# A change to a kernel

A Trainium2 kernel in raw Bass. Each change is traced through the code before it is run; then its result is given, and at the end why.

## The inputs

From the reference program:

~~~python
D_MODEL = 2048
BATCH = 1
SEQ = 256
DEPTH = 2
N_HEADS_MLA = 8
QK_NOPE_DIM = 128
QK_ROPE_DIM = 64
V_HEAD_DIM = 128
Q_LORA_RANK = 512
KV_LORA_RANK = 256
D_MLA = N_HEADS_MLA * V_HEAD_DIM
ROPE_THETA = 10000.0
Q_BLOCK = 128
POOL_WINDOWS = (2, 4, 8, 16)
N_POOL_GROUPS = 4
POOL_GROUP_DIM = 128
D_POOL = N_POOL_GROUPS * POOL_GROUP_DIM
N_CONV_HEADS = 4
CONV_HEAD_DIM = 128
D_CONV = N_CONV_HEADS * CONV_HEAD_DIM
CONV_WIDTH = 3
D_MIX = D_MLA + D_POOL + D_CONV
SPLIT_SIZES = (Q_LORA_RANK, KV_LORA_RANK, QK_ROPE_DIM, D_MLA, D_POOL, D_POOL, D_CONV, D_CONV, D_CONV, D_CONV)
D_IN_PROJ = sum(SPLIT_SIZES)
LN_EPS = 1e-5
RMS_EPS = 1e-6
DEEPNORM_ALPHA = (2 * DEPTH) ** 0.25
DEEPNORM_BETA = (8 * DEPTH) ** -0.25
DEPTH_2 = 1
HEAD_DIM = D_MODEL // 16
FOX_HEADS = 6
SWA_HEADS = 6
SWA_KV_HEADS = 2
MEM_HEADS = 4
MEM_LEN = 256
WINDOW = 128
D_FF = 5632
EPS = 1e-6
NEG_INF = -1e30
FOX_W = FOX_HEADS * HEAD_DIM
SWA_Q_W = SWA_HEADS * HEAD_DIM
MEM_W = MEM_HEADS * HEAD_DIM
def setup_inputs(seed=0):
    out = dict(first_inputs(seed))
    for name, value in second_inputs(seed + 1).items():
        if name != "x":
            out[name + "_2"] = value
    return out
def setup_inputs(seed=0):
    import zlib
    import numpy as np
    out = dict(_drawn_inputs(seed))
    spreads = {}
    factors = {'emb_ln_g': 4.604,
     'emb_ln_b': 4.037,
     'q_norm_g': 8.0,
     'kv_norm_g': 8.0,
     'pool_scale': 3.94,
     'b_out': 18.048,
     'ln_g': 3.582,
     'ln_b': 2.944,
     'ffn1_norm_2': 6.46,
     'mix_norm_2': 6.278,
     'mem_norm_2': 8.0,
     'fox_q_gain_2': 8.0,
     'fox_k_gain_2': 8.0,
     'swa_q_gain_2': 8.0,
     'swa_k_gain_2': 8.0,
     'swa_sinks_2': 31.352,
     'mem_q_gain_2': 8.0,
     'mem_k_gain_2': 8.0,
     'ffn2_norm_2': 7.394}
    for name, (base, spread) in spreads.items():
        noise = np.random.default_rng([zlib.crc32(name.encode()), seed]).standard_normal(out[name].shape)
        drawn = base * np.exp(spread * noise) if base else spread * noise
        out[name] = __import__('jax').numpy.asarray(drawn.astype(out[name].dtype))
    for name, factor in factors.items():
        out[name] = (out[name] * factor).astype(out[name].dtype)
    return out
~~~

## The kernel

This version passes the check below. Parts that the changes do not touch are left out, as marked.

~~~python
from contextlib import ExitStack
import numpy as np
import concourse.bass as bass
from concourse import mybir
F32 = mybir.dt.float32
F32R = mybir.dt.float32r
I32 = mybir.dt.int32
ALU = mybir.AluOpType
ACT = mybir.ActivationFunctionType
AX = mybir.AxisListType
P = 128
D = 2048
S = 256
KT = D // P
TB = S // P
DEPTH = 2
HEADS = 8
ROPE = 64
QLAT, KVLAT = 512, 256
KQ, KKV = QLAT // P, KVLAT // P
GROUPS = 4
# ... lines 22 to 45 left out
for _name, _width in (
        ("emb_g", KT), ("emb_b", KT), ("ffn1_g", KT), ("mix_g", KT), ("mem_g", KT), ("ffn2_g", KT),
        ("ln_g", DEPTH * KT), ("ln_b", DEPTH * KT), ("b_out", DEPTH * KT),
        ("q_g", DEPTH * KQ), ("kv_g", DEPTH * KKV), ("pool_s", DEPTH * GROUPS), ("conv", DEPTH * 3 * GROUPS),
# ... lines 50 to 54 left out
class Region:
    def __init__(self, name, slabs, pieces, tiles, groups):
        self.name, self.n, self.pieces, self.tiles, self.groups = name, slabs, pieces, tiles, groups
        self.blocks = sum(pieces)
def plan():
    regions = []
    for layer in range(DEPTH):
# ... lines 62 to 69 stand in the diff
            regions += [Region("nat0", 4, (8, 8), TB, 2), Region("heads", 24, (8, 8), 6 * TB, 2),
                        Region("nat1", 4, (8, 8), TB, 2), Region("mixout", KT, (8, 8), KT, 2)]
        for c in range(CHUNKS):
            regions += [Region(f"up{part}{c}", 2 * CT, (8, 8), 2 * CT, 2),
                        Region(f"down{part}{c}", 2 * KT, (6, 5), KT, 2)]
    s = t = g = pairs = lows = 0
    used = {}
    for r in regions:
# ... lines 78 to 84 stand in the diff
                                      ("pool", "pool"), ("mem", "natural"), ("nat", "natural"), ("heads", "natural"),
                                      ("out", "natural"))
                       if r.name.startswith(n)), "tile")
        r.layer = int(r.name[-1]) if r.name[-1].isdigit() else 0
        r.array = {"in_": "w_in", "uq": "w_uq", "uk": "w_uk", "uv": "w_uv", "pool": "w_pool", "out": "w_out",
                   "mem": "w_mem", "nat": "w_nat", "heads": "w_heads", "mixout": "w_mixout",
                   "up1": "w_up1", "up2": "w_up2", "down1": "w_down1", "down2": "w_down2"}[
                       next(n for n in ("in_", "uq", "uk", "uv", "pool", "out", "mem", "nat", "heads",
# ... lines 93 to 95 left out
        r.looped = r.name.startswith(("up", "down")) and r.name != "down11"
        r.first = 4 if r.name in ("up10", "up20") else 0
        if r.looped:
            assert r.s0 % 4 == 0 and r.t0 % 2 == 0
        r.pair0 = pairs
        if r.name.startswith("up"):
# ... lines 102 to 104 left out
REGIONS = plan()
REG = {r.name: r for r in REGIONS}
# ... lines 107 to 120 left out
NORMS = ("emb", "ln0", "ln1", "ffn1", "mix", "ffn2")
N_OF = {n: i for i, n in enumerate(NORMS)}
LAYER_NORMS = ("emb", "ln0", "ln1")
SPLIT_NORMS = ("emb", "ln0", "ln1", "mix", "ffn2")
SQUARE_NORMS = ("ffn1", "mix", "ffn2")
GAIN_OF = {"mix": ("mix_g", "down11"), "ffn2": ("ffn2_g", "mixout")}
# ... lines 127 to 129 left out
FILL = {"mem0": "ln0", "mem1": "ln1"}
# ... lines 131 to 133 left out
def head_steps(put, n, slot, last):
    put(slot, "scores", n)
    put(slot + 1, "exps", n)
    put(slot + 2, "turn", n)
    put(last, "mixv", n)
MLA_ALL = DEPTH * HEADS
SWA0, FOX0 = 4, 10
PAIRS = ["mem_q", "mem_q", "swa_k", "swa_q", "swa_q", "swa_q", "fox_k", "fox_q", "fox_k", "fox_q", "fox_k", "fox_q"]
MIX_ORDER = [(2, 0, 1, 3)] * DEPTH + [(0, 1, 2, 3)]
# ... lines 143 to 150 stand in the diff
    if layer == 0:
        put(2, "tables")
        put(13, "memory_squares", 0)
        put(14, "memory_squares", 1)
        put(15, "memory_scale")
    put(8, "lat_square", layer)
    put(9, "lat_scale", layer)
    put(10, "lat_split", layer)
# ... lines 159 to 165 stand in the diff
        put(24 + 2 * g, "pool", layer, g)
        put(25 + 2 * g, "silu", layer, 8 + g, 9 + g)
        put(33 + 4 * g, "silu", layer, 12 + g, 13 + g)
        put(35 + 4 * g, "conv", layer, g)
    for slot, c in zip((44, 45, 46), MIX_ORDER[layer]):
        put(slot, "mix_split", layer, c)
    ln = f"ln{layer}"
    put(48 + 4, "shift", ln)
    put(48 + 5, "moments", ln, 0)
    put(48 + 8, "moments", ln, 1)
    put(48 + 12, "moments", ln, 2)
    for n in range(4):
        put(48 + 10 + n, "memory", 8 * layer + 2 * n, 8 * layer + 2 * n + 2)
    put(3, "row", layer)
    for c in range(4):
        put(4 + c, "residual", layer, c)
    return steps
def mix_steps():
    steps = {}
    def put(slot, *step):
        where = (("nat0", slot) if slot < 4 else ("heads", slot - 4) if slot < 28 else ("nat1", slot - 28)
                 if slot < 32 else ("after", slot - 32))
        steps.setdefault(where, []).append(step)
# ... lines 189 to 205 left out
    for half in range(2):
# ... lines 207 to 223 left out
def build(nc, t):
    with ExitStack() as ctx:
# ... lines 226 to 243 left out
        KB = 1024
# ... lines 245 to 258 left out
        pooled = at("pooled", [P, GROUPS, 2 * S], F32R, work + 8 * KB)
# ... lines 260 to 265 left out
        mix = at("mix", [P, KT, S], F32, work + 46 * KB)
# ... lines 267 to 270 left out
        lowsum = at("lowsum", [P, 2, S], F32)
# ... lines 272 to 274 left out
        gate = at("gate", [P, S], F32)
        silu_g = at("silu_g", [P, S], F32)
        up = at("up", [P, S], F32)
        prod = at("prod", [P, S], F32)
# ... lines 279 to 306 left out
        acc = [bank(f"acc{i}", [P, 2 * S]) for i in range(2)]
        score = [bank(f"score{i}", [P, TB, S]) for i in range(2)]
# ... lines 309 to 318 left out
        products = sem("products")
        low_ready = sem("low_ready")
        stored = sem("stored")
# ... lines 322 to 347 left out
        gated = sem("gated")
# ... lines 349 to 361 left out
        mix_final, mix_h, mix_l = sem("mix_final"), sem("mix_h"), sem("mix_l")
# ... lines 363 to 371 left out
        def walk(eng, slot, between, chain=None):
            for name in ORDER:
                r = REG[name]
                between(name)
                if r.looped:
                    first = r.first
# ... lines 378 to 405 left out
        def wait_slot_free(eng, r, k, i, piece):
            v = free_after(r, k, i, piece)
            if v is not None:
                eng.wait_ge(products, v)
# ... lines 410 to 432 left out
        def chunk_there(eng, ln, c, b):
            eng.wait_ge(stored, REG["out" + ln[2:]].t0 + TB * c + b + 1)
# ... lines 435 to 446 left out
        def tiles_done(r, k, i):
            T = r.t0
# ... lines 449 to 464 left out
        def natural_groups(r, tile):
            before = 0
            for name in ORDER:
                if name == r.name:
                    return before + tile // TB + 1
                before += REG[name].tiles // TB if REG[name].kind == "natural" else 0
# ... lines 471 to 475 left out
        def natural_dest(r, tile):
            if r.name == "heads":
                return heads_in(tile % TB)[:, :]
            if r.name[:3] == "mem":
                return (memv, stage)[tile // TB][:, tile % TB, :]
            dest = {"nat0": v_nat, "nat1": v_nat}.get(r.name, v_mla)
            c = tile // TB if r.name != "nat1" else 1
            return dest[:, tile % TB, 512 * c:512 * (c + 1)]
        def tile_dest(r, tile):
            if r.name[:4] == "in_a":
                return lat[:, tile, :] if tile < 8 else mix[:, tile - 8, :]
            if r.kind == "uq":
                return q[:, tile, :]
            if r.kind == "uk":
# ... lines 490 to 497 stand in the diff
            if n < MLA_ALL:
                h = n % HEADS
# ... lines 500 to 519 left out
        def pair_of(p):
            return feat[:, 2 * p:2 * p + 2, :], PAIRS[p]
        def halves_of(a):
# ... lines 523 to 534 stand in the diff
        @block.sync
        def _(eng):
            cut = AT["upto"][0]
# ... lines 538 to 540 left out
            def slot(r, k, i):
# ... lines 542 to 547 left out
                if r.name[:4] == "in_b" and k == 1:
                    eng.wait_ge(stored, REG[f"uk{r.layer}"].t0)
# ... lines 550 to 557 left out
                if r.name[:3] == "out" and k == 8:
                    eng.wait_ge(stored, r.t0 + TB)
                    eng.dma_start(mem_b[:, :, S:2 * S], t["mem"][:, 8 * r.layer:8 * r.layer + 8, :])\
                        .then_inc(mem_in[r.layer], 16)
                if r.name[:4] == "in_a" and k == 5:
                    if r.layer:
                        eng.wait_ge(products, r.g0)
# ... lines 565 to 569 left out
            def between(name):
                if name == "end":
                    cuts = (0, 8, 12, 14, 15, KT)
                    for lo, hi in zip(cuts, cuts[1:]):
                        eng.wait_ge(stored, REGIONS[-1].t0 + hi)
                        eng.dma_start(t["out"][:, lo:hi, :], x[:, lo:hi, :]).then_inc(out_done, 16)
                    eng.wait_ge(out_done, 16 * (len(cuts) - 1))
            walk(eng, slot, between)
# ... lines 578 to 590 stand in the diff
                return last
            def slot(r, k, i):
                steps = steps_at(r, k, i)
# ... lines 594 to 598 left out
                        do(*step)
                s = r.s0 + k
                pos_ = s % SPLIT
# ... lines 602 to 610 stand in the diff
                if r.name in TOGETHER and k == 1:
                    return
                if r.name in TOGETHER and k == 0:
                    banks = bank_free(0, 4), bank_free(1, 4)
                    for b in range(KT):
# ... lines 616 to 621 left out
                        for n in range(2):
                            last = product(banks[n], high[:, (s + n) % SPLIT, at_], low[:, (s + n) % SPLIT, at_],
                                           xs[:, b, :], b == 0, b == KT - 1)
                            if n:
                                if b == KT - 1:
                                    last.then_inc(products, 2)
                            elif b % 8 == 7:
                                last.then_inc(products, 1)
                elif r.kind == "tile":
                    a = bank_free(k, 4)
                    for b in range(KT):
# ... lines 633 to 642 left out
                        last = product(a, *hl(b), in_mix(r)[:, b, :], b == 0, b == KT - 1)
                        if b % 8 == 7:
                            last.then_inc(products, 1)
# ... lines 646 to 652 stand in the diff
                        last = product(a, *hl(b), hidden[:, HALF * half + b, :], half == 0 and b == 0,
                                       half == 1 and b == HALF - 1)
                        if b in (r.pieces[0] - 1, HALF - 1):
                            last.then_inc(products, 1)
                elif r.kind in ("uq", "uk"):
                    eng.wait_ge(lat_ready, r.layer + 1)
                    per, src = (KQ, 0) if r.kind == "uq" else (KKV, KQ)
                    for m in range(r.groups):
                        a = bank_free(k * r.groups + m, 0)
                        for b in range(per):
                            if m * per + b in (0, r.pieces[0]):
                                piece_ready(int(m * per + b > 0))
                            last = product(a, *hl(m * per + b), lats[:, src + b, :], b == 0, b == per - 1)
                        last.then_inc(products, 1)
                elif r.kind == "pool":
# ... lines 668 to 676 stand in the diff
                    for b in range(TB):
                        a = bank_free(TB * k + b, 0)
                        for c in range(KKV):
# ... lines 680 to 682 left out
                        last.then_inc(products, 1)
                else:
                    q_ = k % r.per
                    for piece in range(2):
                        for step in halfway if piece else []:
                            do(*step)
                        if r.name in FILL and k >= 2:
                            turn_chunk(FILL[r.name], 2 * (k - 2) + piece)
# ... lines 691 to 697 stand in the diff
                                at_ = kt
                                if b == 0 and r.name == "nat0":
                                    wait_split(eng, "mix", kt)
                                if b == 0 and r.name[:3] == "mem":
                                    eng.wait_ge(mem_l, 8 * r.layer + kt + 1)
                                if r.name[:3] == "out":
                                    at_ = 4 * MIX_ORDER[r.layer][q_] + c
# ... lines 705 to 710 left out
                        last.then_inc(products, 1)
            def do(kind, *a):
# ... lines 713 to 719 left out
                elif kind == "memory_feature":
                    half = a[0]
# ... lines 722 to 729 left out
                elif kind == "feature":
                    c, half = a
# ... lines 732 to 734 left out
                    if c or half:
                        eng.wait_ge(pair_done, 2 + 2 * c + half)
# ... lines 737 to 741 left out
                elif kind == "forget":
                    for kt in (KT - 2, KT - 1):
                        wait_split(eng, "mix", kt)
                    eng.wait_ge(variance, N_OF["mix"] + 1)
# ... lines 746 to 773 left out
                elif kind == "scores":
# ... lines 775 to 778 left out
                    if what == "mla":
                        layer = n // HEADS
                        eng.wait_ge(stored, REG[f"in_b{layer}"].t0)
                        eng.wait_ge(roped, 2 * layer + 2)
                    else:
                        eng.wait_ge(stored, REG["heads"].t0)
# ... lines 785 to 800 left out
                elif kind == "mixv":
# ... lines 802 to 806 left out
                    if what == "fox" and h >= 2:
                        eng.wait_ge(stored, REG["mixout"].t0)
# ... lines 809 to 844 left out
        def _(eng):
            def split_high(piece, r, k, i):
# ... lines 847 to 849 left out
                wait_slot_free(eng, r, k, i, piece)
                eng.activation(high[:, s % SPLIT, piece * 8 * P:(8 * piece + n) * P],
                               raw[:, s % RAW, at_:at_ + n * P], ACT.Copy).then_inc((highs_a, highs_b)[piece], 1)
            def slot(r, k, i):
# ... lines 854 to 863 left out
                done = tiles_done(r, k, i)
                early = early_of(r, done)
                for nth, (tile, per, prod_, pper) in enumerate(done + [(None,) * 4]):
                    if nxt and nth == early:
                        split_high(0, *nxt)
                    if tile is None:
                        break
                    T = r.t0 + tile
# ... lines 872 to 881 stand in the diff
                            eng.wait_ge(late_gate, pair + 1)
                            if pair:
                                eng.wait_ge(hidden_done, pair)
                            eng.activation(silu_g[:, :], gate[:, :], ACT.Silu).then_inc(silu_done, 1)
                    elif r.name[:2] == "up" and k % 2 == 0:
                        pair = r.pair0 + k // 2
                        eng.wait_ge(stored, val(T + 1, per, i))
                        if i is not None or pair:
                            eng.wait_ge(hidden_done, val(pair, 2, i))
                        eng.activation(silu_g[:, :], gate[:, :], ACT.Silu).then_inc(silu_done, 1)
                if nxt and early < 0:
                    split_high(0, *nxt)
            def natural_out(r, k, tile, prod_):
                if r.quiet:
                    return
                T, b = r.t0 + tile, tile % TB
                if r.kind == "natural" and b == 0:
                    eng.wait_ge(first_half, natural_groups(r, tile))
                else:
                    eng.wait_ge(products, prod_)
                wait_staged(eng, r, tile)
                scale = 1.0
                if r.name[:3] == "nat" or r.name == "heads":
                    eng.wait_ge(token_scale, 1)
                    scale = token[:, 2, b:b + 1]
# ... lines 907 to 913 stand in the diff
                eng.wait_ge(variance, N_OF[name] + 1)
                if name == "mix":
                    eng.activation(token[:, 1, :], token[:, 0, :], ACT.Sqrt).then_inc(root, 1)
# ... lines 917 to 931 left out
            def layer_norm(name, fill):
                n, r = LAYER_NORMS.index(name), REG[AFTER_NORM[name]]
# ... lines 934 to 956 left out
                for j in range(KT // 2):
# ... lines 958 to 965 left out
                    from_ = [turn_banks[j % 4][:, m * S:(m + 1) * S] for m in range(2)]
                    if j % 2 == 0:
# ... lines 968 to 970 left out
                        for m in range(2):
                            kt = tile_in_bank(name, j, m)
                            eng.activation(affine_to(name, j, m), from_[m], ACT.Identity, bias=p_(b, o_ + kt),
                                           scale=p_(g, o_ + kt)).then_inc(embedded, 1)
                        continue
                    if name == "ln1":
                        for kt in range(2 * j - 2, 2 * j + 2):
# ... lines 978 to 981 left out
                            eng.activation(xs[:, kt, 0:S], x[:, kt, :], ACT.Copy, scale=p_("ffn1_g", kt)).then_inc(split_h, 1)
                        continue
                    eng.wait_ge(embedded, KT // 2 * n + j + 1)
                    eng.activation(xs[:, 2 * j - 2:2 * j, 0:S], halves_of(affine[(j - 1) % 4]), ACT.Copy).then_inc(split_h, 2)
                    eng.wait_ge(embedded_v, KT // 2 * n + j + 1)
                    eng.activation(xs[:, 2 * j:2 * j + 2, 0:S], halves_of(affine[j % 4]), ACT.Copy).then_inc(split_h, 2)
# ... lines 988 to 1004 left out
            def do(kind, *a):
# ... lines 1006 to 1014 left out
                elif kind == "memory":
                    for n in range(*a):
                        src, to, gain, there = memory_tile(n)
                        eng.wait_ge(there, 16)
                        eng.activation(to[:, 0:S], src, ACT.Copy, scale=gain).then_inc(mem_h, 1)
# ... lines 1020 to 1029 left out
                elif kind == "memory_normed":
                    eng.wait_ge(stored, REG["mem1"].t0 + 2 * TB)
# ... lines 1032 to 1037 left out
                elif kind == "memory_feature":
                    half = a[0]
                    eng.wait_ge(mem_turned, half + 1)
# ... lines 1041 to 1046 left out
                elif kind == "gain":
                    name, kt = a
                    gain, source = GAIN_OF[name]
                    eng.wait_ge(stored, REG[source].t0 + kt + 1)
                    if kt == 0:
                        eng.wait_ge(products, REG[source].g0)
                    eng.activation(xs[:, kt, 0:S], x[:, kt, :], ACT.Copy, scale=p_(gain, kt)).then_inc(split_h, 1)
                elif kind == "lat_square":
                    eng.wait_ge(stored, REG[f"in_a{a[0]}"].t0 + KQ + KKV)
# ... lines 1056 to 1060 left out
                elif kind == "silu":
                    layer, lo, hi = a
                    eng.wait_ge(stored, gate_stored(layer, hi - 1))
                    eng.activation(mix[:, lo:hi, :], mix[:, lo:hi, :], ACT.Silu).then_inc(gated, 1)
                elif kind == "normed":
# ... lines 1066 to 1068 left out
                    for b in range(TB):
                        eng.wait_ge(stored, REG["heads"].t0 + TB * c + b + 1)
# ... lines 1071 to 1076 left out
                elif kind == "feature":
                    c, half = a
                    pair, gain = pair_of(2 * c + half)
                    eng.wait_ge(head_turned, 2 * c + half + 1)
                    eng.activation(flat(pair), sums[:, :], ACT.Copy, scale=p_(gain)).then_inc(pair_done, 1)
# ... lines 1082 to 1098 left out
                elif kind == "turn":
# ... lines 1100 to 1104 left out
                    if head_spec(n)[0] == "mem":
                        eng.activation(flat(out_), flat(turn_ps[:, :, :]), ACT.Copy).then_inc(turned_s, 1)
                    else:
                        eng.activation(out_[:, 0, :], turn_ps[:, 0, :], ACT.Copy)
                        eng.activation(out_[:, 1, P:S], turn_ps[:, 1, P:S], ACT.Copy).then_inc(turned_s, 1)
                elif kind == "mix_split":
                    layer, c = a
                    at_ = MIX_ORDER[layer].index(c)
# ... lines 1113 to 1123 stand in the diff
            def between(name):
                for step in after_steps(name):
                    do(*step)
# ... lines 1127 to 1136 left out
        def _(eng):
            chain = Chain(eng, dve_order)
            step_ = chain.step
            def split_low(piece, r, k, i):
                s = r.s0 + k
                n, at_ = r.pieces[piece], piece * r.pieces[0] * P
                w = slice(piece * 8 * P, (8 * piece + n) * P)
                eng.wait_ge((highs_a, highs_b)[piece], val(s + 1, 4, i))
                eng.tensor_tensor(low[:, s % SPLIT, w], raw[:, s % RAW, at_:at_ + n * P], high[:, s % SPLIT, w].bitcast(F32),
                                  ALU.subtract).then_inc((lows_a, lows_b)[piece], 1)
            def slot(r, k, i):
# ... lines 1148 to 1157 left out
                done = tiles_done(r, k, i)
                early = early_of(r, done)
                for nth, (tile, per, prod_, pper) in enumerate(done):
                    if nxt and nth == early:
                        split_low(0, *nxt)
                    store(r, k, i, tile, per)
                if nxt and not 0 <= early < len(done):
# ... lines 1165 to 1172 stand in the diff
                else:
                    eng.wait_ge(first_half, natural_groups(r, tile))
                def done(ins, and_wait=False):
                    ins.then_inc(stored, 1)
                    if and_wait:
                        eng.wait_ge(stored, val(T + 1, per, i))
                if r.name[:3] == "out":
                    b, w = tile % TB, slice(512 * (tile // TB), 512 * (tile // TB + 1))
                    done(eng.tensor_tensor(z[:, b, w], acc[T % 2][:, :], x_tok[:, b, w], ALU.add))
                elif r.kind in ("natural", "uv"):
                    b = tile % TB
                    if r.name == "mem1" and tile >= TB:
                        done(eng.tensor_tensor(stage[:, b, :], acc[T % 2][:, :], stage[:, b, :], ALU.add))
                        return
                    if r.name == "mem1":
                        done(eng.scalar_tensor_tensor(out=memv[:, b, :], in0=acc[T % 2][:, :], scalar=mem_inv[:, 8 + b:9 + b],
# ... lines 1189 to 1195 stand in the diff
                        done(eng.tensor_scalar(to, from_, mem_inv[:, 8 + b:9 + b], None, ALU.mult))
                    else:
                        done(eng.tensor_copy(to, from_))
                elif r.name == "up10" and i is None and k < LATE:
                    done(eng.tensor_tensor(late[k], first, second, ALU.add), True)
                    for pair in range(LATE // 2) if k == LATE - 1 else []:
                        eng.tensor_tensor(gate[:, :], late[2 * pair], factor[:, :], ALU.mult).then_inc(late_gate, 1)
                        step_(eng.tensor_tensor(up[:, :], late[2 * pair + 1], factor[:, :], ALU.mult))
                        eng.wait_ge(silu_done, pair + 1)
                        step_(eng.tensor_tensor(hidden[:, pair, 0:S], silu_g[:, :], up[:, :], ALU.mult))
                        step_(eng.tensor_tensor(prod[:, :], silu_g[:, :], up[:, :], ALU.mult))
                        eng.tensor_tensor(hidden[:, pair, S:2 * S], prod[:, :], hidden[:, pair, 0:S].bitcast(F32),
                                          ALU.subtract).then_inc(hidden_done, 1)
                        eng.wait_ge(hidden_done, pair + 1)
                elif r.name[:2] == "up":
                    out_ = gate if k % 2 == 0 else up
                    step_(eng.tensor_tensor(out_[:, :], first, second, ALU.add))
                    done(eng.tensor_tensor(out_[:, :], out_[:, :], factor[:, :], ALU.mult), True)
# ... lines 1214 to 1217 left out
                    step_(eng.tensor_tensor(hidden[:, hid, 0:S], silu_g[:, :], up[:, :], ALU.mult))
                    step_(eng.tensor_tensor(prod[:, :], silu_g[:, :], up[:, :], ALU.mult))
                    eng.tensor_tensor(hidden[:, hid, S:2 * S], prod[:, :], hidden[:, hid, 0:S].bitcast(F32),
                                      ALU.subtract).then_inc(hidden_done, 1)
                    eng.wait_ge(hidden_done, val(r.pair0 + k // 2 + 1, 2, i))
                elif r.kind == "down":
                    xt = x[:, val(tile, per, i), :]
                    step_(eng.scalar_tensor_tensor(out=xt, in0=first, scalar=0.5, in1=xt, op0=ALU.mult, op1=ALU.add))
                    done(eng.tensor_tensor(xt, xt, second, ALU.add), r.name == "down11")
                    if r.name == "down11":
                        add_squares("mix", late_moment, late_moment[:, 0:S], xt, tile == KT - 1)
                elif r.name == "mixout":
                    xt = x[:, tile, :]
                    step_(eng.tensor_tensor(xt, first, xt, ALU.add))
# ... lines 1232 to 1248 stand in the diff
                if count:
                    ins.then_inc(mix_final, 1)
                    eng.wait_ge(mix_final, count)
                else:
                    step_(ins)
# ... lines 1254 to 1308 left out
            def do(kind, *a):
# ... lines 1310 to 1314 left out
                elif kind == "memory":
                    for n in range(*a):
                        src, to, gain, _ = memory_tile(n)
# ... lines 1318 to 1346 left out
                elif kind == "residual":
                    layer, c = a
                    w = slice(512 * c, 512 * (c + 1))
                    for b in range(TB):
                        ins = eng.scalar_tensor_tensor(out=x_tok[:, b, w], in0=z[:, b, w], scalar=ALPHA, in1=rows[:, 0, w],
                                                       op0=ALU.mult, op1=ALU.mult)
                    step_(ins)
                    for b in range(TB):
                        ins = eng.tensor_tensor(x_tok[:, b, w], x_tok[:, b, w], rows[:, 1, w], ALU.add)
# ... lines 1356 to 1388 left out
                elif kind == "rope_k":
                    layer = a[0]
                    eng.wait_ge(tables, 1)
                    eng.wait_ge(stored, REG[f"in_a{layer}"].t0 + 8)
# ... lines 1393 to 1396 left out
                    eng.wait_ge(swapped, 64 * (layer + 1))
                    rotate(q[:, HEADS:, :], rope_b[:, :, :], *wide, q[:, HEADS:, :], rope_b[:, :, :], 2 * layer + 2)
                elif kind == "conv":
# ... lines 1400 to 1406 stand in the diff
                    for back in (1, 2):
                        step_(eng.scalar_tensor_tensor(out=y[:, back:S], in0=u[:, 0:S - back], scalar=tap(2 - back),
                                                       in1=y[:, back:S], op0=ALU.mult, op1=ALU.add))
                    eng.wait_ge(gated, gates_done(layer, 12 + g))
                    step_(eng.tensor_tensor(mix[:, 12 + g, :], mix[:, 12 + g, :], y, ALU.mult))
                elif kind == "pool":
# ... lines 1413 to 1415 left out
                    eng.wait_ge(stored, REG[f"in_b{layer}"].t0 + 2 * g + 1)
# ... lines 1417 to 1431 left out
                    eng.wait_ge(pool_ready, GROUPS * layer + g + 1)
# ... lines 1433 to 1443 left out
                elif kind == "forget":
                    eng.wait_ge(logits, 1)
                    step_(eng.tensor_copy(prod[0:FOX, :], sums[0:FOX, S:2 * S]))
                    eng.tensor_tensor(up[0:FOX, :], sums[0:FOX, 0:S], prod[0:FOX, :], ALU.add).then_inc(logit_rows, 1)
# ... lines 1448 to 1482 left out
                elif kind == "mixv":
# ... lines 1484 to 1490 left out
                    else:
                        eng.tensor_copy(mix[:, dest, :], head_ps[n % 2][:, 0:S]).then_inc(head_out, 1)
            def shifted_scores(n):
# ... lines 1494 to 1500 left out
                if what == "fox":
                    eng.wait_ge(decay_done, FOX)
                    for b in range(TB):
                        w = keys_seen(what, b)
                        ins = eng.scalar_tensor_tensor(out=pr[:, b, 0:w], in0=sc[:, b, 0:w], scalar=cum[:, b, h:h + 1],
# ... lines 1506 to 1508 left out
                for b in range(TB):
                    w = keys_seen(what, b)
                    to, from_ = pr[:, b, 0:w], sc[:, b, 0:w]
                    if what == "mla":
                        ins = eng.scalar_tensor_tensor(out=to, in0=from_, scalar=MLA_SCALE, in1=causal[:, b, 0:w],
# ... lines 1514 to 1516 left out
                    elif what == "fox":
                        ins = eng.tensor_tensor(to, to, causal[:, b, 0:w], ALU.add)
                    else:
                        ins = eng.scalar_tensor_tensor(out=to, in0=dist[:, b, 0:w], scalar=-slope, in1=from_,
# ... lines 1521 to 1665 left out
        self.eng, self.sem, self.n, self.i, self.per = eng, sem, 0, None, 0
# ... lines 1667 to 1687 left out
def layout(inp):
# ... lines 1689 to 1693 left out
    half = ROPE // 2
    first = [arange(QLAT + KVLAT), starts["kr"] + arange(P) % ROPE, starts["kr"] + (arange(P) + half) % ROPE,
# ... lines 1696 to 1703 left out
    uq = [_tiles(a["w_uq"][l], np.concatenate([nope] + rope)) for l in range(DEPTH)]
# ... lines 1705 to 1713 left out
    for part in ("1", "2"):
        up = np.stack([_tiles(a[f"ffn{part}_{n}_2"][0]) for n in ("gate", "up")], 1)
# ... lines 1716 to 1766 left out
~~~

## The check

Each version is built for the chip and then run in the instruction-level simulator with its race detector on. The run must end, and the outputs must be finite and agree with the reference within bounds. A version can fail by a data race, a semaphore race, a deadlock, NaN or inf, wrong values, a read of memory that it has not written, or a refusal by the build. The simulator fills memory that was never written with NaN and refuses most reads of bytes that still belong to an earlier tile.

## Change 1, to the kernel above

~~~diff
--- before.py
+++ after.py
@@ -62,8 +62,9 @@
         regions += [
             Region(f"in_a{layer}", 16, (8, 8), 16, 2), Region(f"uq{layer}", 4, (4, 8), 12, 3),
             Region(f"uk{layer}", 1, (8, 8), 8, 8), Region(f"uv{layer}", 2, (4, 4), 2 * TB, 2),
-            Region(f"in_b{layer}", 8, (8, 8), 8, 2), Region(f"pool{layer}", 1, (2, 2), 4, 4),
-            Region(f"in_c{layer}", 16, (8, 8), 16, 2),
+            Region(f"in_b{layer}", 8, (8, 8), 8, 2),
+            Region(f"in_c{layer}", 2, (8, 8), 2, 2), Region(f"pool{layer}", 1, (2, 2), 4, 4),
+            Region(f"in_d{layer}", 14, (8, 8), 14, 2),
             Region(f"out{layer}", KT, (8, 8), 4 * TB, 2), Region(f"mem{layer}", 4, (8, 8), 2 * TB, 2)]
     for part in (1, 2):
         if part == 2:
@@ -78,7 +79,7 @@
         r.s0, r.t0, r.g0 = s, t, g
         s, t, g = s + r.n, t + r.tiles, g + r.n * r.groups
         r.l0 = lows
-        r.quiet = r.name[:3] == "out" or r.name == "mem1"
+        r.quiet = r.name[:3] == "out" or r.name == "mem1" or r.name[:4] == "pool"
         lows += 0 if r.quiet else r.tiles
         r.per = 2 if r.name[:3] == "mem" else 4
         r.kind = next((k for n, k in (("up", "tile"), ("down", "down"), ("uq", "uq"), ("uk", "uk"), ("uv", "uv"),
@@ -143,8 +144,8 @@
 def layer_steps(layer):
     steps = {}
     def put(slot, *step):
-        for name, first in (("in_a", 0), ("uq", 16), ("uk", 20), ("uv", 21), ("in_b", 23), ("pool", 31),
-                            ("in_c", 32), ("out", 48)):
+        for name, first in (("in_a", 0), ("uq", 16), ("uk", 20), ("uv", 21), ("in_b", 23), ("in_c", 31),
+                            ("pool", 33), ("in_d", 34), ("out", 48)):
             r = REG[f"{name}{layer}"]
             if first <= slot < first + r.n:
                 steps.setdefault((r.name, slot - first), []).append(step)
@@ -159,7 +160,7 @@
     put(11, "rope_k", layer)
     put(23, "rope_q", layer)
     put(13, "silu", layer, 0, 4)
-    put(17, "silu", layer, 4, 8)
+    put(24, "silu", layer, 4, 8)
     for h, slot in enumerate((24, 26, 28, 32, 34, 36, 38, 40)):
         head_steps(put, layer * HEADS + h, slot, slot + 3)
     for g in range(GROUPS):
@@ -490,8 +491,8 @@
                 return kn[:, tile, :]
             if r.name[:4] == "in_b":
                 return branch[:, 3, :] if tile % 2 == 0 else mix[:, 8 + tile // 2, :]
-            if r.name[:4] == "in_c":
-                g, e = tile // 4, tile % 4
+            if r.name[:4] in ("in_c", "in_d"):
+                g, e = (tile + 2 * (r.name[:4] == "in_d")) // 4, (tile + 2 * (r.name[:4] == "in_d")) % 4
                 return mix[:, 12 + g, :] if e == 0 else branch[:, e - 1, :]
             raise AssertionError(r.name)
         def head_spec(n):
@@ -523,12 +524,24 @@
             return a[:, :].rearrange("p (b s) -> p b s", b=2)
         def flat(a):
             return a.rearrange("p b s -> p (b s)")
+        def pool_bank(r, g):
+            return acc[(r.t0 + g // 2) % 2][:, S * (g % 2):S * (g % 2) + S]
+        def conv_tile(layer, n):
+            return REG[f"in_c{layer}"].t0 + n if n < 2 else REG[f"in_d{layer}"].t0 + n - 2
+        def four_banks(r):
+            return r.kind in ("uq", "uk", "uv")
+        def acc_of(r, T):
+            if four_banks(r):
+                return (acc[0][:, :], acc[1][:, :], flat(score[0][:, :, :]), flat(score[1][:, :, :]))[T % 4]
+            return acc[T % 2][:, :]
+        def lowsum_of(r, T):
+            return (prod, up)[T % 2][:, :] if four_banks(r) and T % 4 >= 2 else lowsum[:, T % 2, :]
         def gate_stored(layer, tile):
             if tile < 8:
                 return REG[f"in_a{layer}"].t0 + 8 + tile + 1
             if tile < 12:
                 return REG[f"in_b{layer}"].t0 + 2 * (tile - 8) + 2
-            return REG[f"in_c{layer}"].t0 + 4 * (tile - 12) + 1
+            return conv_tile(layer, 4 * (tile - 12)) + 1
         def gates_done(layer, tile):
             return 10 * layer + (tile // 4 + 1 if tile < 8 else tile - 5)
         block = ctx.enter_context(nc.Block())
@@ -578,13 +591,13 @@
         @block.tensor
         def _(eng):
             def product(bank_, hi, lo, moving, start, stop):
-                eng.matmul(bank_[:, :], hi, moving, start=start, stop=False)
+                eng.matmul(bank_, hi, moving, start=start, stop=False)
                 return eng.matmul(bank_[:, S:2 * S], lo, moving[:, 0:S], start=False, stop=stop)
             def product_natural(bank_, still, hi, lo, b, start, stop):
                 xh, xl = still[:, b * P:(b + 1) * P], still[:, S + b * P:S + (b + 1) * P]
-                eng.matmul(bank_[:, :], xh, hi, start=start, stop=False)
-                eng.matmul(bank_[:, :], xl, hi, start=False, stop=False)
-                return eng.matmul(bank_[:, :], xh, lo, start=False, stop=stop)
+                eng.matmul(bank_, xh, hi, start=start, stop=False)
+                eng.matmul(bank_, xl, hi, start=False, stop=False)
+                return eng.matmul(bank_, xh, lo, start=False, stop=stop)
             def sum_over_features(out, tiles):
                 for n, a in enumerate(tiles):
                     last = eng.matmul(out, ones, a, start=(n == 0), stop=(n == len(tiles) - 1))
@@ -602,9 +615,11 @@
                 def piece_ready(piece):
                     eng.wait_ge((lows_a, lows_b)[piece], val(s + 1, 4, i))
                 def bank_free(tile, per):
-                    if r.t0 + tile >= 2:
+                    if four_banks(r):
+                        eng.wait_ge(stored, max(r.t0 + tile - 3, REG[f"in_a{r.layer}"].t0 + 15 + (r.t0 + tile) % 2))
+                    elif r.t0 + tile >= 2:
                         eng.wait_ge(stored, val(r.t0 + tile - 1, per, i))
-                    return acc[(r.t0 + tile) % 2]
+                    return acc_of(r, r.t0 + tile)
                 def hl(b):
                     b += (8 - r.pieces[0]) * (b >= r.pieces[0])
                     return high[:, pos_, b * P:(b + 1) * P], low[:, pos_, b * P:(b + 1) * P]
@@ -646,7 +661,7 @@
                 elif r.kind == "down":
                     half = k % 2
                     eng.wait_ge(hidden_done, r.hidden0 + HALF * (half + 1))
-                    a = bank_free(k // 2, 2) if not half else acc[(r.t0 + k // 2) % 2]
+                    a = bank_free(k // 2, 2) if not half else acc_of(r, r.t0 + k // 2)
                     for b in range(HALF):
                         if b in (0, r.pieces[0]):
                             piece_ready(int(b > 0))
@@ -668,9 +683,14 @@
                     piece_ready(0)
                     piece_ready(1)
                     for g in range(GROUPS):
-                        a = bank_free(g, 0)
+                        a = pool_bank(r, g)
+                        if g % 2 == 0:
+                            eng.wait_ge(stored, r.t0 + g // 2 - 1)
                         eng.wait_ge(pool_ready, GROUPS * r.layer + g + 1)
-                        product(a, *hl(g), pooled[:, g, :], True, True).then_inc(products, 1)
+                        hi, lo = hl(g)
+                        eng.matmul(a, hi, pooled[:, g, 0:S], start=True, stop=False)
+                        eng.matmul(a, hi, pooled[:, g, S:2 * S], start=False, stop=False)
+                        eng.matmul(a, lo, pooled[:, g, 0:S], start=False, stop=True).then_inc(products, 1)
                 elif r.kind == "uv":
                     piece_ready(0)
                     piece_ready(1)
@@ -691,7 +711,7 @@
                         piece_ready(piece)
                         for b in range(TB):
                             tile = TB * (k // r.per) + b
-                            a = bank_free(tile, 0) if q_ == 0 and piece == 0 else acc[(r.t0 + tile) % 2]
+                            a = bank_free(tile, 0) if q_ == 0 and piece == 0 else acc_of(r, r.t0 + tile)
                             for c in range(2 * piece, 2 * piece + 2):
                                 w = slice(c * 512, (c + 1) * 512)
                                 kt = 4 * q_ + c
@@ -872,10 +892,14 @@
                     if r.kind in ("natural", "uv"):
                         natural_out(r, k, tile, prod_)
                         continue
+                    if r.kind == "pool":
+                        continue
                     eng.wait_ge(products, val(prod_, pper, i))
-                    if T >= 2:
+                    if four_banks(r):
+                        eng.wait_ge(stored, max(T - 3, REG[f"in_a{r.layer}"].t0 + 15 + T % 2))
+                    elif T >= 2:
                         eng.wait_ge(stored, val(T - 1, per, i))
-                    eng.activation(lowsum[:, T % 2, :], acc[T % 2][:, S:2 * S], ACT.Copy,
+                    eng.activation(lowsum_of(r, T), acc_of(r, T)[:, S:2 * S], ACT.Copy,
                                    scale=0.5 if r.kind == "down" else 1.0).then_inc(low_ready, 1)
                     if r.name == "up10" and i is None and k < LATE:
                         for pair in range(LATE // 2) if k == LATE - 1 else []:
@@ -907,7 +931,7 @@
                 elif r.name == "mem0" and tile < TB:
                     eng.wait_ge(mem_scaled, 1)
                     scale = mem_inv[:, 8 + b:9 + b]
-                eng.activation(natural_dest(r, tile)[:, 0:S], acc[T % 2][:, 0:S], ACT.Copy, scale=scale)\
+                eng.activation(natural_dest(r, tile)[:, 0:S], acc_of(r, T)[:, 0:S], ACT.Copy, scale=scale)\
                     .then_inc(low_ready, 1)
             def take_root(name):
                 eng.activation(dummy[:, :], ones[:, 0:1], ACT.Sqrt)
@@ -1113,11 +1137,11 @@
                     if layer == DEPTH:
                         eng.wait_ge(head_out, MLA_ALL + FOX + SWA + MEM)
                     elif c == 2:
-                        eng.wait_ge(mix_final, 2 * layer + 1)
+                        eng.wait_ge(stored, REG[f"in_d{layer}"].t0)
                         eng.wait_ge(scores_done, HEADS * (layer + 1))
-                        eng.wait_ge(products, REG[f"in_c{layer}"].g0)
+                        eng.wait_ge(products, REG[f"in_d{layer}"].g0)
                     elif c == 3:
-                        eng.wait_ge(mix_final, 2 * layer + 2)
+                        eng.wait_ge(mix_final, layer + 1)
                     else:
                         eng.wait_ge(head_out, HEADS * (layer + 1))
                     eng.activation(mixs[:, 4 * c:4 * c + 4, 0:S], mix[:, 4 * c:4 * c + 4, :], ACT.Copy).then_inc(mix_h, 1)
@@ -1165,8 +1189,10 @@
                     split_low(0, *nxt)
             def store(r, k, i, tile, per):
                 T = r.t0 + tile
-                first, second = acc[T % 2][:, 0:S], lowsum[:, T % 2, :]
-                if not r.quiet:
+                first, second = acc_of(r, T)[:, 0:S], lowsum_of(r, T)
+                if r.kind == "pool":
+                    eng.wait_ge(products, r.g0 + tile + 1)
+                elif not r.quiet:
                     eng.wait_ge(low_ready, val(r.l0 + tile + 1, per, i))
                 elif tile % TB:
                     eng.wait_ge(products, r.g0 + r.groups * (k + 1))
@@ -1189,7 +1215,7 @@
                                                       in1=memv[:, b, :], op0=ALU.mult, op1=ALU.add))
                         return
                     wait_staged(eng, r, tile)
-                    to, from_ = natural_dest(r, tile)[:, S:2 * S], acc[T % 2][:, S:2 * S]
+                    to, from_ = natural_dest(r, tile)[:, S:2 * S], acc_of(r, T)[:, S:2 * S]
                     if r.name[:3] == "nat" or r.name == "heads":
                         done(eng.tensor_scalar(to, from_, token[:, 2, b:b + 1], None, ALU.mult))
                     elif r.name == "mem0" and tile < TB:
@@ -1232,17 +1258,16 @@
                     done(eng.tensor_tensor(xt, xt, second, ALU.add), True)
                     add_squares("ffn2", moment, moment_sq[:, :], xt, tile == KT - 1)
                 elif r.kind == "pool":
-                    done(eng.tensor_tensor(gate[:, :], first, second, ALU.add), True)
                     eng.wait_ge(gated, gates_done(r.layer, 8 + tile))
-                    ins = eng.scalar_tensor_tensor(out=mix[:, 8 + tile, :], in0=gate[:, :],
+                    ins = eng.scalar_tensor_tensor(out=mix[:, 8 + tile, :], in0=pool_bank(r, tile),
                                                    scalar=p_("pool_s", GROUPS * r.layer + tile),
                                                    in1=mix[:, 8 + tile, :], op0=ALU.mult, op1=ALU.mult)
-                    final(ins, 2 * r.layer + 1 if tile == GROUPS - 1 else None)
-                elif r.name[:4] == "in_c" and tile % 4 == 3:
+                    done(ins, True)
+                elif r.name[:4] == "in_d" and tile % 4 == 1:
                     done(eng.tensor_tensor(branch[:, 2, :], first, second, ALU.add), True)
-                    g = tile // 4
+                    g = (tile + 2) // 4
                     ins = eng.tensor_tensor(mix[:, 12 + g, :], mix[:, 12 + g, :], branch[:, 2, :], ALU.mult)
-                    final(ins, 2 * r.layer + 2 if g == GROUPS - 1 else None)
+                    final(ins, r.layer + 1 if g == GROUPS - 1 else None)
                 else:
                     done(eng.tensor_tensor(tile_dest(r, tile), first, second, ALU.add))
             def final(ins, count):
@@ -1400,7 +1425,7 @@
                     layer, g = a
                     def tap(w):
                         return p_("conv", (3 * layer + w) * GROUPS + g)
-                    eng.wait_ge(stored, REG[f"in_c{layer}"].t0 + 4 * g + 3)
+                    eng.wait_ge(stored, conv_tile(layer, 4 * g + 2) + 1)
                     u, y = silu_g[:, :], scale_c[:, 0:S]
                     step_(eng.tensor_tensor(u, branch[:, 0, :], branch[:, 1, :], ALU.mult))
                     step_(eng.tensor_scalar(y, u, tap(2), None, ALU.mult))
~~~

### Trace

1. The hunks, in the order of the diff.
- `plan`: `in_c` is cut to 2 slabs and 2 tiles and moved before `pool`. A new `in_d` has 14 slabs and 14 tiles.
- `quiet` gains `pool`, so `r.l0`, the base for `low_ready`, no longer counts its 4 tiles.
- `layer_steps`: the slot map becomes `in_c` 31, `pool` 33, `in_d` 34. The silu of tiles 4 to 7 moves from slot 17 to 24.
- `tile_dest`: `in_d` tiles are shifted by 2 into `mix` and `branch`.
- New helpers: `pool_bank` (two pool tiles per `acc` bank), `conv_tile`, `four_banks`, `acc_of` (adds `score[0]`, `score[1]`), `lowsum_of` (adds `prod`, `up`).
- PE: `product` and `product_natural` take an AP. `bank_free` gets a four-bank form. Pool matmuls write 256 columns.
- ACT: pool is skipped, `acc_of` and `lowsum_of` are used, and the `mix_split` waits change.
- DVE: pool waits on `products` and reads PSUM itself. `in_d` takes over the final conv product. `mix_final` counts once per layer.
- The conv wait now uses `conv_tile`.

2. Tile numbers. With `s = t = g = ... = 0`, layer 0 gives `in_a` t0 0, `uq` 16, `uk` 28, `uv` 36, `in_b` 40, `in_c` 48, `pool` 50, `in_d` 54, `out` 68, `mem` 76, and layer 1 starts at 80. The old tile sum 4+16 equals 2+4+14 and the old slab sum 16+1 equals 2+1+14, so the later `t0` and `s0`, the `s0 % 4` and `t0 % 2` assertions included, keep their values. `in_d` starts with `in_`, so `w_in` is still its array. The lines that compute its offset there are left out.

3. Do the shifted conv indices agree? `in_c` tiles 0 and 1 are e 0 and 1 of g 0. `in_d` tile 0 is e 2 into `branch[1]`. Tile 1 is e 3, and `tile % 4 == 1` catches tiles 1, 5, 9, 13, with g = 0, 1, 2, 3. The conv step of g 0 at slot 35 is `in_d` k = 1 and waits `conv_tile(layer, 2) + 1` = 55, which is tile 54 stored. For g 3 it is slot 47, n = 14, tile 66, wait 67, just before tile 67. These indices close.

4. Does the silu count survive the move? The increments run at slots 13, 24, 25, 27, 29, 31, 33, 37, 41, 45. `gates_done` asks 1, 2, 3..6 for tiles 8 to 11 and 7..10 for tiles 12 to 15. Slot 24 still comes before slot 25, so the order is the same. The silu of tile 12 waits `in_c.t0 + 1` = 49 and runs at slot 33, after slot 31 wrote it. It closes.

5. Four banks, first trips. T = 16 uses `acc[0]` and waits max(13, 15) = 15, so tile 14, the last even `in_a` tile, is stored. T = 17 waits 16 for tile 15. T = 18 uses `score[0]`, T = 19 `score[1]`. T = 20 waits 17, so tile 16 has left `acc[0]`. Middle, T = 30: `score[0]` waits 27, tile 26 stored. Last, T = 39: `score[1]` waits 36, tile 35 stored. Layer 1 has t0 = 80, also a multiple of 4, so the parity is the same.

6. Leaving the four banks: `in_b` T = 40 uses `acc[0]` and waits 39; the last user of `acc[0]` is tile 36. T = 41 waits 40; the last user is tile 37. The scores step waits `stored` at `in_b.t0` = 40, so tiles 38 and 39 have left the score banks before a head writes them. These transitions close.

7. Are `prod` and `up` free as low sums? ACT writes `prod` for T % 4 = 2 only after `stored` reaches T - 3, so the DVE read of T - 4 is complete. At the entry, `in_a` tile 14 or 15 is stored, behind the earlier DVE work. DVE reads after `low_ready`. Hidden scratch uses in the `rope_k` and memory steps are left out; nothing printed conflicts.

8. `low_ready` without pool: ACT executes `continue` for pool before its increment, and `lows` adds 0. `in_d` l0 then follows `in_c` l0 by 2, which matches. `stored` still gets one increment per pool tile from `done(ins, True)`. `mix_final` reaches layer + 1 once, at g = 3, and `mix_split` 3 waits that. `mix_split` 2 waits `in_d.t0`, all four pool tiles stored, and `in_d.g0`, all pool matmuls done. These close.

9. The pool arithmetic: hi·pooled_high, hi·pooled_low and lo·pooled_high into one 256-column range give the same sum as before. The three instructions form one accumulation group. The second group of a bank uses `start=True` over the other columns. By the Trainium skill's PSUM page this clears bits in the bank and not data, and the first group is already finished on the in-order queue, so its value stays. The DVE operation has one PSUM input, one SBUF tensor and an SBUF output, which is legal.

10. Entry into the pool banks: g = 0 uses `acc[50 % 2]` = `acc[0]` columns 0 to 255 and waits `stored` ≥ 49, which is tile 48 gone from `acc[0]`. g = 2 uses `acc[1]` and waits 50, tile 49 gone. On leaving, T = 54 waits 53 (pool tiles 0 to 2), T = 55 waits 54. Those close.

11. Inside a pair, what separates PE from DVE? For g = 0 the last matmul does `.then_inc(products, 1)`, bringing it to `r.g0 + 1`. DVE tile 0 has `eng.wait_ge(products, r.g0 + tile + 1)`, satisfied by exactly that value, then waits `gated`, then reads `pool_bank(r, 0)`: `acc[0]`, columns 0 to 255. PE meanwhile takes g = 1. The wait on `stored` stands under `if g % 2 == 0:`, so g = 1 waits only `pool_ready` for its own group, set by the slot 26 step. It writes `acc[0]`, columns 256 to 511.

12. Can another wait order these two? `gated` for tile 8 is raised by ACT at slot 25 and says nothing about PE g = 1. DVE does not ask `r.g0 + 2` before tile 0. PE asks no `stored` of tile 50 until T = 54 (wait 53). The weight waits, `piece_ready(0)` and `piece_ready(1)`, stand before the loop. So nothing printed orders the DVE read of tile 0 with the PE write of g = 1. The pair g = 2 and 3 has the same gap in `acc[1]`: `stored` ≥ 50 is asked by g = 2 and g = 3 asks nothing more.

13. Do disjoint columns save it? The bytes differ, so no value is overwritten. The PSUM page of the Trainium skill says a TensorE write and a VectorE read of one bank and quadrant at once are a collision, disjoint columns included, and that the hardware does not stall. Both accesses cover all 128 partitions, hence every quadrant. The old pool tile had a whole bank and a `bank_free` wait on each tile, which ordered this. The natural stores also make DVE wait `low_ready` before it touches a bank ACT is reading.

14. Whether the two overlap in time depends on DVE. If it is waiting at tile 0, its read begins as g = 1's matmuls begin. If head or conv work delays DVE past g = 1, no collision occurs in that pair. A check of order finds it either way; one on bytes alone would not.

15. The rest is consistent: tile counts, `stored`, `low_ready`, `gated` and the four-bank waits close, and no cycle of waits appears. The fault met first is the unordered DVE read of pool tile 0 against the PE write of tile 1 in the same bank. It needs no unusual schedule. The forecast is a data race in the form of a PSUM bank conflict; the remaining doubt is whether the check treats disjoint columns of one bank as conflicting.

Verdict before the run: it fails with a data race (chance of passing: 33 in 100).

### Result

The version failed with a data race.

~~~text
PsumBankConflict: PSUM bank conflict (core 0): DVE READ(acc0) and the earlier PE WRITE(acc0) both use PSUM bank 0, partitions 0-31, and nothing orders them: the earlier instruction is PE instruction #1059 and engine DVE is only synchronized with PE instructions through #1056.
Prior Instruction I-2497 :  PE Matmult out=[dt.float32@acc0_set+256:[[512, 128], [1, 256]]] in=[dt.float32r@pooled_71_set+512:[[2048, 128], [1, 256]], dt.float32r@low_51_set+2176:[[4096, 128], [1, 128]]] start_tensor_calc=False stop_tensor_calc=True tile_size=(128, 128) tile_position=(0, 0)  update:S[products]++1
Current Instruction I-14990 : DVE TensorScalarPtr wait:S[gated]>=3 out=[dt.float32@mix_78_set+2048:[[4096, 128], [1, 256]]] in=[dt.float32@acc0_set:[[512, 128], [1, 256]], dt.float32@par_101_set+204:[[2064, 128], [1, 1]], dt.float32@mix_78_set+2048:[[4096, 128], [1, 256]]] op0=AluOpType.mult reverse0=False op1=AluOpType.mult reverse1=False apply_transpose=False is_tensor_scalar_addr=False is_scalar_tensor_tensor=True is_tensor_tensor_scan=False negate_second_output=False  update:S[stored]++1
~~~

## Trying a fix

Steps 11 and 12 found this: DVE's read of `acc0` for pool tile 0 waits only `r.g0 + tile + 1`, while PE #1059 is group 1's last matmul into columns 256 to 511, and DVE knows PE only through #1056. Tiles 2 and 3 repeat it.

~~~diff
--- before.py
+++ after.py
@@ -1192,5 +1192,5 @@
                 first, second = acc_of(r, T)[:, 0:S], lowsum_of(r, T)
                 if r.kind == "pool":
-                    eng.wait_ge(products, r.g0 + tile + 1)
+                    eng.wait_ge(products, r.g0 + 2 * (tile // 2) + 2)
                 elif not r.quiet:
                     eng.wait_ge(low_ready, val(r.l0 + tile + 1, per, i))
~~~

Tiles 0 and 1 now wait `r.g0 + 2`, tiles 2 and 3 `r.g0 + 4`, so each bank is read after both of its groups. Group 1 needs only its `pool_ready`, raised by slot 26, and no pool tile's store, so no cycle forms. T = 54 and T = 55 still wait 53 and 54. The doubt lies in later parts that the first failure hid, such as `in_d` offsets in left-out lines and layer 1. Chance of passing: 82 in 100.

The patched version passed the check.

The run confirms that waiting for the pair removes the conflict in both layers, and that `in_d` and layer 1 pass; it was not run on a chip. The patch cures the fault and keeps the change, giving up the overlap of DVE's read of tile 0 or 2 with PE's next group. "Waits only" is too strong: DVE also waits `gated`. "Needs only its `pool_ready`" omits `piece_ready`. No other printed place needs mending.

## Why change 1 failed

The deciding rule is in the Trainium skill's PSUM page: a TensorE write and a VectorE read of one bank and quadrant at the same time collide even in disjoint columns. Before the change each pool tile had a whole bank at a time, and `bank_free` waited for the store of the bank's previous tile. The page reports error 1004 and mostly wrong data for colliding reads, so on a chip the results could be wrong where the two overlap in time; this was not run on a chip.

The trace in hindsight. The forecast was right. Steps 11 to 13 decided it. The doubt of step 15, whether disjoint columns of one bank count as a conflict, is settled: the check objects to them. Step 14's doubt about timing did not matter to the check, which asks for an order. Step 7 on `prod` and `up` and step 2 on the `w_in` offset rested partly on left-out lines; the patched version's pass supports them in the simulator only.

To carry over. When a change packs two tiles that used separate PSUM banks into one bank, check that another engine's read of the first is ordered before or after the matmuls of the second wherever they share a quadrant, since disjoint columns do not prevent a bank collision.
